# A change to a kernel

A Trainium2 kernel in raw Bass. Each change is traced through the code before it is run; then its result is given, and at the end why.

## The inputs

From the reference program:

~~~python
D_MODEL = 1024
BATCH = 1
SEQ = 512
DEPTH = 1
CHUNK = 64
Q_BLOCK = 2 * CHUNK
MIX_WIDTH = D_MODEL
POOL_WIDTH = MIX_WIDTH // 2
POOL_WINDOWS = (2, 4, 8, 16)
POOL_GROUP = POOL_WIDTH // len(POOL_WINDOWS)
ATTN_WIDTH = MIX_WIDTH - POOL_WIDTH
ATTN_HEADS = 8
HEAD_DIM = ATTN_WIDTH // ATTN_HEADS
IN_WIDTH = POOL_WIDTH + 3 * ATTN_WIDTH + ATTN_HEADS
PEER_HEADS = 8
PEER_KEYS = 128
PEER_EXPERTS = PEER_KEYS * PEER_KEYS
PEER_QUERY = 256
PEER_TOPK = 16
PEER_TOKEN_BLOCK = 128
EPS = 1e-6
kernel_name = "hybrid_pool_fox_peer_block"
_drawn_inputs = setup_inputs
def setup_inputs(seed: int = 0) -> dict:
    key = jax.random.key(seed)
    ks = jax.random.split(key, 16)
    f32 = jnp.float32
    nrm = lambda k, shape, s: jax.random.normal(k, shape, f32) * s
    return {
        "x": jax.random.normal(ks[0], (BATCH, SEQ, D_MODEL), f32),
        "norm1_g": 1.0 + nrm(ks[1], (DEPTH, D_MODEL), 0.02),
        "w_in": nrm(ks[2], (DEPTH, D_MODEL, IN_WIDTH), D_MODEL ** -0.5),
        "b_forget": jax.random.uniform(ks[3], (DEPTH, ATTN_HEADS), f32, 1.0, 4.0),
        "q_norm_g": 1.0 + nrm(ks[4], (DEPTH, ATTN_HEADS, HEAD_DIM), 0.02),
        "k_norm_g": 1.0 + nrm(ks[5], (DEPTH, ATTN_HEADS, HEAD_DIM), 0.02),
        "w_pool": nrm(ks[6], (DEPTH, len(POOL_WINDOWS), POOL_GROUP, POOL_GROUP), POOL_GROUP ** -0.5),
        "pool_scale": 1.0 + nrm(ks[7], (DEPTH, POOL_WIDTH), 0.02),
        "w_out": nrm(ks[8], (DEPTH, MIX_WIDTH, D_MODEL), MIX_WIDTH ** -0.5),
        "norm2_g": 1.0 + nrm(ks[9], (DEPTH, D_MODEL), 0.02),
        "w_query": nrm(ks[10], (DEPTH, D_MODEL, PEER_HEADS * PEER_QUERY), D_MODEL ** -0.5),
        "peer_sub_keys": nrm(ks[11], (DEPTH, 2, PEER_KEYS, PEER_QUERY // 2), (PEER_QUERY // 2) ** -0.5),
        "expert_u": nrm(ks[12], (DEPTH, PEER_EXPERTS, D_MODEL), D_MODEL ** -0.5),
        "expert_v": nrm(ks[13], (DEPTH, PEER_EXPERTS, D_MODEL), PEER_HEADS ** -0.5),
    }
def setup_inputs(seed=0):
    import zlib
    import numpy as np
    out = dict(_drawn_inputs(seed))
    spreads = {}
    factors = {'q_norm_g': 17.762, 'k_norm_g': 17.301, 'pool_scale': 8.341, 'norm2_g': 12.949}
    for name, (base, spread) in spreads.items():
        noise = np.random.default_rng([zlib.crc32(name.encode()), seed]).standard_normal(out[name].shape)
        drawn = base * np.exp(spread * noise) if base else spread * noise
        out[name] = __import__('jax').numpy.asarray(drawn.astype(out[name].dtype))
    for name, factor in factors.items():
        out[name] = (out[name] * factor).astype(out[name].dtype)
    return out
~~~

## The kernel

This version passes the check below. Parts that the changes do not touch are left out, as marked.

~~~python
import concourse.bass as bass
from concourse import mybir
from contextlib import ExitStack
F32 = mybir.dt.float32
F32R = mybir.dt.float32r
U32 = mybir.dt.uint32
ALU = mybir.AluOpType
ACT = mybir.ActivationFunctionType
AX = mybir.AxisListType
P = 128
T = 512
D = 1024
KD = D // P
TB = T // P
HEADS, DH = 8, 64
WINDOWS = (2, 4, 8, 16)
PH = 8
TOPK = 16
NKEY = 128
NCH = 128
# ... lines 21 to 41 stand in the diff
N_VEC = 29
def program(nc, xT, wst, vecs, consts, w_pool, keysT, uT, v, out):
    g_dram = nc.dram_tensor("gates_dram", (NCH, P, T), F32, kind="Internal").ap()
    a_dram = nc.dram_tensor("a_dram", (STORED, P, T), F32, kind="Internal").ap()
    f_dram = nc.dram_tensor("forget_dram", (HEADS, T), F32, kind="Internal").ap()
    ctx = ExitStack()
    with ctx:
        def sb(name, shape, dt=F32, where=ctx):
            return where.enter_context(nc.sbuf_tensor(name, shape, dt))
        def sem(name):
            return ctx.enter_context(nc.semaphore(name))
        cst = sb("cst", [P, N_CONST])
        vec = sb("vec", [P, N_VEC])
        x = sb("x", [P, KD, T])
        hh = sb("hh", [P, KD, T], F32R)
        hl = sb("hl", [P, KD, T], F32R)
        raw = sb("raw", [P, RAW, D])
        wh = sb("wh", [P, SPLIT, D], F32R)
        wl = sb("wl", [P, SPLIT, D], F32R)
        act_a = sb("act_a", [P, 2, T])
        norms = ExitStack()
# ... lines 63 to 69 stand in the diff
        mh = sb("mh", [P, KD, T], F32R, mixers)
        ml = sb("ml", [P, KD, T], F32R, mixers)
        qn = sb("qn", [P, 4, T], where=mixers)
        kn = sb("kn", [P, 4, T], where=mixers)
        vs = sb("vs", [P, TB, T], where=mixers)
        pr = sb("pr", [P, 2, TB, T], where=mixers)
        pT = sb("pT", [P, 2, 1280], where=mixers)
        nf = sb("nf", [P, 2, T], where=mixers)
        zc = sb("zc", [P, 2, T], where=mixers)
# ... lines 79 to 84 stand in the diff
        rsum = sb("rsum", [P, 2, TB], where=mixers)
        rrec = sb("rrec", [P, 2, TB], where=mixers)
        wp = sb("wp", [P, 4, P], where=mixers)
        mixers.close()
        retr = ExitStack()
        keys = sb("keys", [P, 2, NKEY], where=retr)
# ... lines 91 to 112 left out
        gbuf = sb("gbuf", [P, 2, NCH, P], where=gate)
# ... lines 114 to 126 left out
        bank = [ctx.enter_context(nc.psum_tensor(f"bank{i}", [P, T], F32)) for i in range(8)]
        GP = 2
        SS, PV = 2, 3
        S_BANK, PT_BANK = 4, 6
        ident = cst[:, C_ID:C_ID + P]
        iota = cst[:, C_IOTA:C_IOTA + P]
# ... lines 133 to 144 stand in the diff
        nf_in = [sem("nf_in0"), sem("nf_in1")]
        s_ready, s_masked, e_ready, p_scaled = sem("s_ready"), sem("s_masked"), sem("e_ready"), sem("p_scaled")
        pt_ready, pt_saved, pv_ready = sem("pt_ready"), sem("pt_saved"), sem("pv_ready")
        att_hi, att_lo = sem("att_hi"), sem("att_lo")
        pool_prod, pool_hi, pool_lo, x1_ready = sem("pool_prod"), sem("pool_hi"), sem("pool_lo"), sem("x1_ready")
        out_done = sem("out_done")
        sc_prod, sc_ready, sc_used = sem("sc_prod"), sem("sc_ready"), sem("sc_used")
        gd_ready, ge_ready, sel_ready = sem("gd_ready"), sem("ge_ready"), sem("sel_ready")
        tr_ready, tr_saved = sem("tr_ready"), sem("tr_saved")
        oh_ready, oh_used, gp_used, gp_stored = sem("oh_ready"), sem("oh_used"), sem("gp_used"), sem("gp_stored")
        a_out = [sem("a_out0"), sem("a_out1")]
        at_in = [sem("at_in0"), sem("at_in1")]
        w_ready, v_hi, v_lo = sem("w_ready"), sem("v_hi"), sem("v_lo")
        y_ready, y_added = sem("y_ready"), sem("y_added")
        vraw_in = [sem("vraw_in0"), sem("vraw_in1")]
        gt_in = [sem("gt_in0"), sem("gt_in1")]
        dve_done = sem("dve_done")
        stored = sem("stored")
# ... lines 163 to 178 stand in the diff
            return {"f": (f_taken, 1), "qk": (zc_ready, n - Q_W + 1), "pool": (zc_ready, n - Q_W + 1),
                    "out": (x1_ready, n - OUT_W + 1)}[kind(n)]
        SQ_QK, SQ_OUT = KD, 2 * KD
        PT_AT = ((0, 512), (512, 384), (896, 384))
        KEY_AT = (0, 512, 896, 1152)
# ... lines 184 to 194 stand in the diff
                    sp.wait_ge(f_stored, 16)
                if 9 <= n < 9 + HEADS:
                    h = n - 9
                    if h >= 2:
                        sp.wait_ge(s_masked, TB * (h - 1))
# ... lines 200 to 208 stand in the diff
                  .then_inc(raw_in[static % RAW], 16)
# ... lines 210 to 229 stand in the diff
                c, q = it * 2 + (g * STORED + j), it * 4 + (2 * g + j)
                sp.wait_ge(v_lo, q + 1)
                sp.dma_start(vraw[:, j, :], v[bass.ds(c, 1)].rearrange("a p n -> p (a n)")).then_inc(vraw_in[j], 16)
                sp.wait_ge(w_ready, q + 1)
                sp.dma_start(gt[:, j, :], g_dram[bass.ds(c, 1)].rearrange("a p n -> p (a n)")).then_inc(gt_in[j], 16)
# ... lines 235 to 250 left out
            sp.wait_ge(stored, 16)
        @block.gpsimd
        def _(pool):
            def split_lo(n, slot_raw, slot):
                pool.wait_ge(w_hi, n + 1)
                pool.tensor_tensor(wl[:, slot, :], raw[:, slot_raw, :], wh[:, slot, :].bitcast(F32), ALU.subtract)\
                    .then_inc(w_lo, 1)
# ... lines 258 to 261 left out
                    .then_inc(v_lo, 1)
            for n in range(QUERY_W):
                split_lo(n, n % RAW, n % SPLIT)
# ... lines 265 to 273 stand in the diff
            def body(it, last=False):
                for g in range(2):
                    for j in range(2):
# ... lines 277 to 284 left out
        def _(act):
            def split_hi(n, static, round_):
                act.wait_ge(raw_in[static % RAW], round_ * 16)
                if static >= SPLIT:
                    act.wait_ge(w_used, n - (SPLIT - 1))
                act.activation(wh[:, static % SPLIT, :], raw[:, static % RAW, :], ACT.Copy).then_inc(w_hi, 1)
            def square(i, src):
# ... lines 292 to 305 stand in the diff
                    if kind(n) == "f":
# ... lines 307 to 312 stand in the diff
                        z = n - Q_W
# ... lines 314 to 333 stand in the diff
                        act.wait_ge(s_masked, TB * i + b + 1)
                        act.activation(pr[:, i % 2, b, 0:(b + 1) * P], pr[:, i % 2, b, 0:(b + 1) * P], ACT.Exp,
                                       bias=nmax[:, i % 2, b:b + 1], accum_out=rsum[:, i % 2, b:b + 1])\
                           .then_inc(e_ready, 1)
                elif what == "attend":
                    for g, (at, size) in enumerate(PT_AT):
                        act.wait_ge(pt_ready, 3 * i + g + 1)
                        if i >= 2:
                            act.wait_ge(pv_ready, i - 1)
                        act.activation(pT[:, i % 2, at:at + size], bank[PT_BANK + (3 * i + g) % 2][:, 0:size],
# ... lines 344 to 373 stand in the diff
                act.wait_ge(out_done, n + (FREE_BANKS + 1 - QUERY_W))
                act.dma_start(a_dram[bass.ds(turn * 2 + j, 1)].rearrange("a p n -> p (a n)"), act_a[:, j, :])\
                   .then_inc(a_out[j], 16)
            with act.Fori(0, ROUNDS) as it:
                for k in range(ROUND_Q):
                    n = QUERY_W + 3 * k
                    rounds = it * (ROUND_W // RAW)
                    act.wait_ge(w_used, it * ROUND_W + (n + 1))
# ... lines 382 to 411 stand in the diff
                s = 2 * g + j
                act.wait_ge(vraw_in[j], it * 32 + 16 * (g + 1))
                act.wait_ge(y_ready, it * 16 + KD * (g + 1))
                act.activation(vh[:, s, :], vraw[:, j, :], ACT.Copy).then_inc(v_hi, 1)
# ... lines 416 to 429 left out
        def _(pe):
            def three(dst, ah, al, bh, bl, start, stop):
                pe.matmul(dst, ah, bh, start=start, stop=False)
                pe.matmul(dst, ah, bl, start=False, stop=False)
# ... lines 434 to 448 stand in the diff
                    for k in range(KD):
                        sum_square(k, ones, k == 0, k == KD - 1)
# ... lines 451 to 474 stand in the diff
                    pe.wait_ge(var_ready, 1 + i)
                    sum_square(SQ_QK + i, block_ones, True, True)
                elif what == "poolmix":
                    pe.wait_ge(zc_used, 9 + i)
                    if i:
# ... lines 480 to 485 stand in the diff
                    rows = slice(DH * (h % 2), DH * (h % 2) + DH)
                    pe.wait_ge(zc_used, 2 * c + 2)
                    for b in range(TB):
# ... lines 489 to 493 left out
                        pe.matmul(bank[S_BANK + n % 2][:, 0:(b + 1) * P], qn[rows, c, b * P:(b + 1) * P],
                                  kn[rows, c, 0:(b + 1) * P], start=True, stop=True).then_inc(s_ready, 1)
                elif what == "attend":
                    h = i
                    pe.wait_ge(p_scaled, TB * (h + 1))
                    for g, pieces in enumerate(([(0, b) for b in range(4)], [(1, b) for b in range(1, 4)],
# ... lines 500 to 503 left out
                        for at, (key, b) in enumerate(pieces):
                            last = pe.transpose(bank[PT_BANK + n % 2][:, at * P:(at + 1) * P],
                                                pr[:, h % 2, b, key * P:(key + 1) * P], ident)
                        last.then_inc(pt_ready, 1)
                    pe.wait_ge(pt_saved, 3 * h + 3)
                    if h:
                        pe.wait_ge(att_lo, h)
                    for key in range(TB):
                        size = (TB - key) * P
                        last = pe.matmul(bank[PV][:, key * P:T], vs[:, key, (h // 2) * P:(h // 2 + 1) * P],
                                         pT[:, h % 2, KEY_AT[key]:KEY_AT[key] + size],
                                         start=(key == 0), stop=(key == TB - 1))
# ... lines 516 to 521 stand in the diff
                pe.wait_ge(w_lo, n + 1)
# ... lines 523 to 528 stand in the diff
                    last = pe.matmul(bank[S_BANK + k % 2][:, b * P:(b + 1) * P], qh[:, k % 2, b * P:(b + 1) * P],
                                     keys[:, k % 2, :], start=True, stop=True)
                last.then_inc(sc_prod, 1)
            with pe.Fori(0, ROUNDS) as it:
                for k in range(ROUND_Q):
                    for j in range(3):
# ... lines 535 to 540 stand in the diff
                    pe.wait_ge(tr_saved, 1)
                for b in range(TB):
# ... lines 543 to 553 stand in the diff
                            last = pe.matmul(bank[GP + k % 2][:, t * P:(t + 1) * P], ohb[:, k % 2, t, :],
# ... lines 555 to 560 stand in the diff
                pe.wait_ge(v_lo, it * 4 + (FREE_V + 2 * g + 2))
                for m in range(KD):
                    pe.wait_ge(y_added, it * 16 + (KD * g + m - 3 + FREE_SUM))
                    for j in range(2):
                        s, at_ = 2 * g + j, slice(m * P, (m + 1) * P)
                        last = three(bank[4 + m % 4][:, :], vh[:, s, at_], vl[:, s, at_], Wh[:, s, :], Wl[:, s, :],
                                     j == 0, j == 1)
                    last.then_inc(y_ready, 1)
            with pe.Fori(0, BODIES) as it:
                for j in range(2):
                    turn(it * 2 + (EXP_W + j), EXP_W + j)
                down(it, 0)
                down(it, 1)
# ... lines 574 to 583 stand in the diff
                instruction.then_inc(dve_done, 1)
            def fence():
                dve.wait_ge(dve_done, base + count)
            def fence_apart():
# ... lines 588 to 595 stand in the diff
                    scale, eps = {"norm1": (1.0 / D, EPS), "norm2": (1.0 / D, EPS),
                                  "ss": (1.0, DH * EPS) if i % 2 == 0 else (1.0 / DH, EPS)}[what]
                    dve.wait_ge(sq_used, {"norm1": KD, "ss": SQ_QK + i + 1, "norm2": 3 * KD}[what])
                    fence()
# ... lines 600 to 614 stand in the diff
                    dst, g = (qn, QG) if i % 2 == 0 else (kn, KG)
                    dve.scalar_tensor_tensor(dst[:, c, :], zc[:, n % 2, :], vec[:, g + c:g + c + 1], rinv[:, :],
# ... lines 617 to 635 stand in the diff
                        dve.scalar_tensor_tensor(fg[:, 1, :], fg[:, 0, :], -1.0, fg[:, 0, :], ALU.mult, ALU.min)\
                           .then_inc(f_abs, 1)
                        dve.wait_ge(f_ln, 2)
# ... lines 639 to 645 left out
                    elif n == Q_W - 1:
                        dve.wait_ge(w_used, Q_W)
                        for b in range(TB):
                            dve.tensor_copy(vs[:, b, :], bank[S_BANK + b][:, :]).then_inc(v_saved, 1)
                    elif kd == "pool":
# ... lines 651 to 671 left out
                        dve.tensor_tensor(pm[:, 0:PAD], pm[:, 0:PAD], zc[:, z % 2, 0:PAD], ALU.subtract)\
                           .then_inc(zc_used, 1)
                    elif kd == "out":
                        m = n - OUT_W
# ... lines 676 to 687 stand in the diff
                    if h >= 2:
                        dve.wait_ge(pt_ready, 3 * (h - 1))
                    for b in range(TB):
# ... lines 691 to 703 left out
                    for b in range(TB):
                        size = (b + 1) * P
                        dve.tensor_scalar(pr[:, h % 2, b, 0:size], pr[:, h % 2, b, 0:size], rrec[:, h % 2, b:b + 1],
                                          None, ALU.mult).then_inc(p_scaled, 1)
# ... lines 708 to 715 stand in the diff
            with dve.Fori(0, ROUNDS) as it:
                base, count = it * RETRIEVE_STEPS + before, 0
                for k in range(4):
                    half = k % 2
                    kt, ku_ = kv[:, half], ku[:, half]
                    s = sc[:, k]
                    dve.wait_ge(sc_ready, it * ROUND_Q + (FREE_BANKS + k + 1))
# ... lines 723 to 842 left out
RETRIEVE_STEPS = 2 * (2 * (4 + 8 + 4 + 3) + 2 + 4 + 8 + 4 + 4 + 3 + 1 + 2 + 2 + 2)
# ... lines 844 to 856 left out
def kernel(x, norm1_g, w_in, b_forget, q_norm_g, k_norm_g, w_pool, pool_scale, w_out,
# ... lines 858 to 861 left out
    a = {n: np.asarray(v) for n, v in dict(x=x, n1=norm1_g, wi=w_in, bf=b_forget, qg=q_norm_g, kg=k_norm_g,
                                           wp=w_pool, ps=pool_scale, wo=w_out, n2=norm2_g, wq=w_query,
                                           sk=peer_sub_keys, u=expert_u, v=expert_v).items()}
    def column_chunks(w):
        n = w.shape[1] // P
        return w.reshape(KD, P, n, P).transpose(2, 1, 0, 3).reshape(n, P, KD * P)
    wi = a["wi"][0]
    forget = np.concatenate([wi[:, 4 * T:], np.zeros((D, P - HEADS), wi.dtype)], axis=1)
# ... lines 870 to 876 stand in the diff
                   np.pad(a["bf"][0], (0, P - HEADS))[:, None]]
    ins = {
        "xT": a["x"][0].T.reshape(KD, P, T).transpose(1, 0, 2),
# ... lines 880 to 891 left out
    aps.append(nc.dram_tensor(_OUT, (P, KD, T), F32, kind="ExternalOutput").ap())
# ... lines 893 to 895 left out
~~~

## The check

Each version is built for the chip and then run in the instruction-level simulator with its race detector on. The run must end, and the outputs must be finite and agree with the reference within bounds. A version can fail by a data race, a semaphore race, a deadlock, NaN or inf, wrong values, a read of memory that it has not written, or a refusal by the build. The simulator fills memory that was never written with NaN and refuses most reads of bytes that still belong to an earlier tile. The race detector takes semaphore waits and drains, with what follows from them, as order. Queue order serves between TensorE's matmuls and transposes, except in the row-tile case below; on another engine it does not order a compute instruction's write after an earlier compute instruction's read, whatever the distance. It also counts as data races, when nothing orders them, two engines on one PSUM bank and 32-partition quadrant, reads included; two matmuls from different row tiles of one tiling mode into one bank and quadrant; and two Pool instructions in which different Q7 cores both read or both write the same 16 partitions, the cores being counted from each operand's start partition. A wait on an engine's compute instruction covers its earlier compute instructions. Most reads of SBUF or PSUM bytes last written under another tensor's name are refused, padding included.

## Change 1, to the kernel above

~~~diff
--- before.py
+++ after.py
@@ -21,21 +21,32 @@
 PAD = 16
 EPS = 1e-6
 LOWEST = -3.0e38
-V_W, Q_W = 1, 5
-POOL_W, OUT_W, QUERY_W = 13, 17, 25
-N_W = QUERY_W + 2 * PH
+VALUES = (0, 1, 3, 4)
+F_W, Q_W = 2, 5
+POOL_W, OUT_W, EARLY_W = 13, 17, 25
+UP_EARLY = 4
+QUERY_W = EARLY_W + UP_EARLY
 RAW, SPLIT = 2, 2
 ROUND_Q, ROUND_U = 4, 8
 ROUND_W = ROUND_Q + ROUND_U
 ROUNDS = 2 * PH // ROUND_Q
 UP_RETR = ROUNDS * ROUND_U
-UP_GATE = 32
-STORED = UP_RETR + UP_GATE
-GATE_W = QUERY_W + ROUNDS * ROUND_W
-EXP_W = GATE_W + UP_GATE
+SOFT_TURNS = (1, 1, 1)
+UP_SOFT = 2 * sum(SOFT_TURNS)
+UP_GATE = 16
+UP_REST = 6
+STORED = UP_EARLY + UP_RETR + UP_SOFT + UP_GATE + UP_REST
+SOFT_W = QUERY_W + ROUNDS * ROUND_W
+GATE_W = SOFT_W + UP_SOFT
+REST_W = GATE_W + UP_GATE
+EXP_W = REST_W + UP_REST
+U_LAG = SOFT_W - (UP_EARLY + UP_RETR)
 BODIES = NCH - STORED >> 1
 GROUP = 4
-GATE_TURNS = 4
+GROUPS = T // GROUP // UP_GATE
+GATE_TURNS = UP_GATE // TB // 2
+PIECES = 4
+PIECE = NCH // PIECES
 C_ID, C_MASK, C_IOTA, C_BLOCK, C_ONES, C_CNT, C_EPS = 0, 128, 256, 384, 512, 640, 704
 N_CONST = 705
 G1, G2, QG, KG, PS, BF = 0, 8, 16, 20, 24, 28
@@ -63,7 +74,6 @@
         root = sb("root", [P, T], where=norms)
         var = sb("var", [P, T], where=norms)
         rinv = sb("rinv", [P, T], where=norms)
-        newt = sb("newt", [P, T], where=norms)
         norms.close()
         slotT = sb("slotT", [P, 3, T])
         mixers = ExitStack()
@@ -79,6 +89,7 @@
         sq = sb("sq", [P, 2, T], where=mixers)
         pad = sb("pad", [P, 3, PAD + T], where=mixers)
         pm = sb("pm", [P, T], where=mixers)
+        newt = sb("newt", [P, T], where=mixers)
         fg = sb("fg", [HEADS, 3, T], where=mixers)
         rmax = sb("rmax", [P, 2, TB], where=mixers)
         nmax = sb("nmax", [P, 2, TB], where=mixers)
@@ -133,12 +144,15 @@
         block_ones = cst[:, C_BLOCK:C_BLOCK + P]
         ones = cst[:, C_ONES:C_ONES + P]
         mask = cst[:, C_MASK:C_MASK + P]
-        in_consts, in_x, in_keys = sem("in_consts"), sem("in_x"), sem("in_keys")
+        in_consts, in_pool, in_keys = sem("in_consts"), sem("in_pool"), sem("in_keys")
+        in_x = [sem(f"in_x{i}") for i in range(4)]
         raw_in = [sem(f"raw_in{i}") for i in range(RAW)]
         w_hi, w_lo, w_used = sem("w_hi"), sem("w_lo"), sem("w_used")
         sq_ready, sq_used = sem("sq_ready"), sem("sq_used")
-        var_ready, root_ready = sem("var_ready"), sem("root_ready")
+        var_ready, ln_ready, root_ready = sem("var_ready"), sem("ln_ready"), sem("root_ready")
         h_ready, h_hi, h_lo = sem("h_ready"), sem("h_hi"), sem("h_lo")
+        g_ready, g_hi, g_lo = sem("g_ready"), sem("g_hi"), sem("g_lo")
+        early_scaled, early_done = sem("early_scaled"), sem("early_done")
         zc_ready, zc_used, v_saved = sem("zc_ready"), sem("zc_used"), sem("v_saved")
         f_taken, f_abs, f_ln, f_done, f_stored = (sem("f_taken"), sem("f_abs"), sem("f_ln"), sem("f_done"),
                                                   sem("f_stored"))
@@ -163,16 +177,16 @@
         FREE_BANKS, FREE_SC, FREE_OH, FREE_A, FREE_V, FREE_W, FREE_Y, FREE_SUM = 2, 4, 2, 16, 2, 2, 2 * KD, KD
         qk = [("proj", Q_W + i) for i in range(8)]
         ss = [("ss", i) for i in range(8)]
-        stages = [("norm1", 0), ("proj", 0)] + [("proj", V_W + i) for i in range(4)]
+        stages = [("norm1", 0)] + [("proj", n) for n in range(Q_W)]
         stages += [qk[0], qk[1], ss[0], qk[2], ss[1], qk[3], ss[2], ("score", 0)]
         fill = [[qk[4], ss[3]], [qk[5], ss[4]], [qk[6], ss[5]], [qk[7], ss[6]], [ss[7], ("proj", POOL_W)],
                 [("proj", POOL_W + 1), ("poolmix", 0)], [("proj", POOL_W + 2), ("poolmix", 1)],
                 [("proj", POOL_W + 3), ("poolmix", 2)]]
         for h in range(HEADS):
             stages += [("score", h + 1)] * (h + 1 < HEADS) + fill[h] + [("attend", h)]
-        stages += [("poolmix", 3)] + [("proj", OUT_W + m) for m in range(KD)] + [("norm2", 0)]
+        stages += [("poolmix", 3)] + [("proj", OUT_W + m) for m in range(KD)] + [("norm2", 0), ("early", 0)]
         def kind(n):
-            return ("f" if n < V_W else "v" if n < Q_W else "qk" if n < POOL_W else "pool" if n < OUT_W else "out")
+            return ("f" if n == F_W else "v" if n < Q_W else "qk" if n < POOL_W else "pool" if n < OUT_W else "out")
         def bank_of(n):
             return n % 2
         def taken(n):
@@ -184,11 +198,14 @@
         block = ctx.enter_context(nc.Block())
         @block.sync
         def _(sp):
-            sp.dma_start(x[:, :, :], xT).then_inc(in_x, 16)
-            sp.dma_start(cst[:, :], consts).then_inc(in_consts, 16)
-            sp.dma_start(vec[:, :], vecs).then_inc(in_consts, 16)
-            sp.dma_start(wp[:, :, :], w_pool).then_inc(in_consts, 16)
+            for i in range(4):
+                sp.dma_start(x[:, 2 * i:2 * i + 2, :], xT[:, 2 * i:2 * i + 2, :]).then_inc(in_x[i], 16)
+                if i == 0:
+                    sp.dma_start(cst[:, :], consts).then_inc(in_consts, 16)
+                    sp.dma_start(vec[:, :], vecs).then_inc(in_consts, 16)
             for n in range(QUERY_W):
+                if n == 4:
+                    sp.dma_start(wp[:, :, :], w_pool).then_inc(in_pool, 16)
                 if n == 9:
                     sp.wait_ge(f_done, 1)
                     sp.dma_start(f_dram, fg[:, 2, :]).then_inc(f_stored, 16)
@@ -200,9 +217,8 @@
                     sp.dma_start(nf[:, h % 2, :], f_dram[h:h + 1, :].broadcast_to([P, T])).then_inc(nf_in[h % 2], 16)
                 if n >= RAW:
                     sp.wait_ge(w_lo, n - RAW + 1)
-                sp.dma_start(raw[:, n % RAW, :], wst[n]).then_inc(raw_in[n % RAW], 16)
-            sp.wait_ge(h_lo, 2 * KD)
-            sp.dma_start(keys[:, :, :], keysT).then_inc(in_keys, 16)
+                sp.dma_start(raw[:, n % RAW, :], wst[n] if n < EARLY_W else uT[n - EARLY_W])\
+                  .then_inc(raw_in[n % RAW], 16)
             def load_w(n, static, src):
                 sp.wait_ge(w_lo, n - (RAW - 1))
                 sp.dma_start(raw[:, static % RAW, :], src.rearrange("a p n -> p (a n)"))\
@@ -210,20 +226,30 @@
             with sp.Fori(0, ROUNDS) as it:
                 for k in range(ROUND_Q):
                     n = QUERY_W + 3 * k
-                    load_w(it * ROUND_W + n, n, wst[bass.ds(it * ROUND_Q + (QUERY_W + k), 1)])
+                    load_w(it * ROUND_W + n, n, wst[bass.ds(it * ROUND_Q + (EARLY_W + k), 1)])
                     for j in range(2):
-                        load_w(it * ROUND_W + (n + 1 + j), n + 1 + j, uT[bass.ds(it * ROUND_U + (2 * k + j), 1)])
+                        load_w(it * ROUND_W + (n + 1 + j), n + 1 + j, uT[bass.ds(it * ROUND_U + (UP_EARLY + 2 * k + j), 1)])
+            def load_u(n, static, row):
+                load_w(n, static, uT[bass.ds(row, 1)])
+            with sp.Fori(0, UP_SOFT // 2) as it:
+                for j in range(2):
+                    load_u(it * 2 + (SOFT_W + j), SOFT_W + j, it * 2 + (UP_EARLY + UP_RETR + j))
             for j in range(2):
-                load_w(GATE_W + j, GATE_W + j, uT[UP_RETR + j:UP_RETR + j + 1])
-            for b in range(TB):
+                load_w(GATE_W + j, GATE_W + j, uT[GATE_W + j - U_LAG:GATE_W + j - U_LAG + 1])
+            for b in range(TB + 1):
+                if b:
+                    sp.wait_ge(gp_used, FREE_BANKS + P // GROUP * b)
                 with sp.Fori(0, GATE_TURNS) as it:
                     for j in range(2):
-                        ahead = 2 * GATE_TURNS * b + j + 2
-                        load_w(it * 2 + (GATE_W + ahead), GATE_W + j, uT[bass.ds(it * 2 + (UP_RETR + ahead), 1)])
-                sp.wait_ge(gp_used, FREE_BANKS + P // GROUP * (b + 1))
-                sp.dma_start(g_dram[:, :, b * P:(b + 1) * P].rearrange("i j t -> j i t"), gbuf[:, b % 2, :, :])\
-                  .then_inc(gp_stored, 16)
-            sp.wait_ge(gp_stored, 16 * TB)
+                        n = GATE_W + 2 * GATE_TURNS * b + j + 2
+                        load_u(it * 2 + n, n, it * 2 + (n - U_LAG))
+                        if b:
+                            part, frames = bass.ds(it * (2 * PIECE) + PIECE * j, PIECE), slice((b - 1) * P, b * P)
+                            sp.dma_start(g_dram[part, :, frames].rearrange("i j t -> j i t"),
+                                         gbuf[:, (b - 1) % 2, part, :]).then_inc(gp_stored, 16)
+            for n in range(GATE_W + 2 * GATE_TURNS * (TB + 1) + 2, EXP_W + 2):
+                load_w(n, n, uT[n - U_LAG:n - U_LAG + 1])
+            sp.wait_ge(gp_stored, 16 * PIECES * TB)
             for j in range(2):
                 sp.wait_ge(a_out[j], FREE_A + 16 * (STORED // 2))
             def load_down(it, g, j):
@@ -265,9 +291,9 @@
             with pool.Fori(0, ROUNDS) as it:
                 for k in range(ROUND_W):
                     split_lo(it * ROUND_W + (QUERY_W + k), (QUERY_W + k) % RAW, (QUERY_W + k) % SPLIT)
-            with pool.Fori(0, UP_GATE // 2) as it:
+            with pool.Fori(0, (EXP_W - SOFT_W) // 2) as it:
                 for j in range(2):
-                    split_lo(it * 2 + (GATE_W + j), (GATE_W + j) % RAW, (GATE_W + j) % SPLIT)
+                    split_lo(it * 2 + (SOFT_W + j), (SOFT_W + j) % RAW, (SOFT_W + j) % SPLIT)
             for j in range(2):
                 split_lo(EXP_W + j, (EXP_W + j) % RAW, (EXP_W + j) % SPLIT)
             pool.sem_inc(v_lo, FREE_V)
@@ -292,14 +318,11 @@
                 if i >= 2:
                     act.wait_ge(sq_used, i - 1)
                 act.activation(sq[:, i % 2, :], src, ACT.Square).then_inc(sq_ready, 1)
-            act.wait_ge(in_consts, 48)
-            act.wait_ge(in_x, 16)
-            split_hi(0, 0, 1)
-            split_hi(1, 1, 1)
             roots = 0
             for what, i in stages:
                 if what == "norm1":
                     for k in range(KD):
+                        act.wait_ge(in_x[k // 2], 16)
                         square(k, x[:, k, :])
                 elif what == "proj":
                     n = i
@@ -307,6 +330,7 @@
                         act.wait_ge(f_abs, 1)
                         act.activation(fg[:, 1, :], fg[:, 1, :], ACT.Exp).then_inc(f_ln, 1)
                         act.wait_ge(f_ln, 1)
+                        act.wait_ge(in_consts, 32)
                         act.activation(fg[:, 1, :], fg[:, 1, :], ACT.Ln, bias=cst[0:HEADS, C_EPS:C_EPS + 1])\
                            .then_inc(f_ln, 1)
                     elif kind(n) in ("qk", "pool"):
@@ -314,20 +338,23 @@
                         act.wait_ge(w_used, n + 1)
                         if z >= 2:
                             act.wait_ge(zc_used, z - 1)
-                        else:
+                        elif z == 0:
                             act.wait_ge(h_lo, KD)
                         act.activation(zc[:, z % 2, :], bank[bank_of(n)][:, :], ACT.Copy).then_inc(zc_ready, 1)
                         if kind(n) == "qk":
                             act.wait_ge(zc_ready, z + 1)
                             square(SQ_QK + z, zc[:, z % 2, :])
                     elif kind(n) == "out":
-                        act.wait_ge(x1_ready, n - OUT_W + 1)
-                        square(SQ_OUT + n - OUT_W, x[:, n - OUT_W, :])
-                    if n + 2 < QUERY_W:
-                        split_hi(n + 2, n + 2, (n + 2) // RAW + 1)
+                        m = n - OUT_W
+                        act.wait_ge(x1_ready, m + 1)
+                        square(SQ_OUT + m, x[:, m, :])
+                        act.wait_ge(g_ready, m + 1)
+                        act.activation(mh[:, m, :], zc[:, m % 2, :], ACT.Copy).then_inc(g_hi, 1)
+                    split_hi(n + 2, n + 2, (n + 2) // RAW + 1)
                 elif what == "poolmix":
                     act.wait_ge(pool_prod, i + 1)
-                    act.activation(mh[:, i, :], bank[SS][:, :], ACT.Copy, scale=vec[:, PS + i:PS + i + 1])\
+                    act.wait_ge(in_consts, 32)
+                    act.activation(hh[:, i, :], bank[SS][:, :], ACT.Copy, scale=vec[:, PS + i:PS + i + 1])\
                        .then_inc(pool_hi, 1)
                 elif what == "score":
                     for b in range(TB):
@@ -344,30 +371,46 @@
                                        ACT.Copy).then_inc(pt_saved, 1)
                     rows = slice(DH * (i % 2), DH * (i % 2) + DH)
                     act.wait_ge(pv_ready, i + 1)
-                    act.activation(mh[rows, 4 + i // 2, :], bank[PV][rows, :], ACT.Copy).then_inc(att_hi, 1)
+                    act.activation(hh[rows, 4 + i // 2, :], bank[PV][rows, :], ACT.Copy).then_inc(att_hi, 1)
                 if what in ("norm1", "ss", "norm2"):
                     act.wait_ge(var_ready, roots + 1)
-                    act.activation(root[:, :], var[:, :], ACT.Sqrt).then_inc(root_ready, 1)
+                    act.activation(root[:, :], var[:, :], ACT.Ln).then_inc(ln_ready, 1)
+                    act.wait_ge(ln_ready, roots + 1)
+                    act.activation(root[:, :], root[:, :], ACT.Exp, scale=-0.5).then_inc(root_ready, 1)
                     roots += 1
                 if what in ("norm1", "norm2"):
-                    base = 0 if what == "norm1" else KD
+                    base, dst = (0, mh) if what == "norm1" else (KD, hh)
                     for k in range(KD):
+                        if what == "norm1" and k in (0, 2):
+                            split_hi(k // 2, k // 2, 1)
                         act.wait_ge(h_ready, base + k + 1)
-                        act.activation(hh[:, k, :], zc[:, k % 2, :], ACT.Copy).then_inc(h_hi, 1)
-                if what == "norm2":
-                    for n in (QUERY_W, QUERY_W + 1):
-                        split_hi(n, n, n // RAW + 1)
+                        if what == "norm2" and k == 0:
+                            act.wait_ge(w_used, EARLY_W)
+                        act.activation(dst[:, k, :], zc[:, k % 2, :], ACT.Copy).then_inc(h_hi, 1)
+                        if what == "norm2" and k in (3, 6):
+                            n = EARLY_W + k // 3 + 1
+                            split_hi(n, n, n // RAW + 1)
+                if what == "early":
+                    for j in range(2):
+                        act.sem_inc(a_out[j], FREE_A)
+                    for i in range(UP_EARLY):
+                        if i % 2 == 0:
+                            n = QUERY_W + i // 2
+                            split_hi(n, n, n // RAW + 1)
+                        act.wait_ge(early_scaled, i + 1)
+                        act.wait_ge(a_out[i % 2], 16 * (i // 2) + FREE_A)
+                        act.activation(act_a[:, i % 2, :], bank[S_BANK + i][:, :], ACT.Gelu).then_inc(early_done, 1)
+                        act.wait_ge(early_done, i + 1)
+                        act.dma_start(a_dram[i], act_a[:, i % 2, :]).then_inc(a_out[i % 2], 16)
+                    act.dma_start(keys[:, :, :], keysT).then_inc(in_keys, 16)
             act.sem_inc(out_done, FREE_BANKS)
             act.sem_inc(sc_ready, FREE_BANKS)
-            for j in range(2):
-                act.sem_inc(a_out[j], FREE_A)
             def next_hi(n, static, rounds):
                 split_hi(n + 2, static + 2, rounds + ((static + 2) // RAW + 1))
             def gelu(n, static, slot):
                 act.wait_ge(w_used, n + 1)
                 act.activation(act_a[:, slot, :], bank[static % 2][:, :], ACT.Gelu).then_inc(out_done, 1)
-            def up_stored(n, static, rounds, u, j):
-                turn = u[0]
+            def up_stored(n, static, rounds, turn, j):
                 act.wait_ge(a_out[j], turn * 16 + FREE_A)
                 gelu(n, static, j)
                 next_hi(n, static, rounds)
@@ -382,30 +425,38 @@
                     act.activation(qh[:, k % 2, :], bank[n % 2][:, :], ACT.Copy).then_inc(out_done, 1)
                     next_hi(it * ROUND_W + n, n, rounds)
                     for j in range(2):
-                        up_stored(it * ROUND_W + (n + 1 + j), n + 1 + j, rounds, (it * (ROUND_U // 2) + k,), j)
+                        up_stored(it * ROUND_W + (n + 1 + j), n + 1 + j, rounds, it * (ROUND_U // 2) + (UP_EARLY // 2 + k), j)
                     act.wait_ge(sc_prod, it * ROUND_Q + (k + 1))
                     act.wait_ge(sc_used, it * ROUND_Q + (k + 1))
                     act.activation(sc[:, k, :, :].rearrange("p b k -> p (b k)"), bank[S_BANK + k % 2][:, :], ACT.Copy)\
                        .then_inc(sc_ready, 1)
+            def ups_stored(first, turns):
+                with act.Fori(0, turns) as it:
+                    for j in range(2):
+                        up_stored(it * 2 + (first + j), first + j, it, it + (first - U_LAG) // 2, j)
+            ups_stored(SOFT_W, SOFT_TURNS[0])
             act.wait_ge(gd_ready, 1)
             act.activation(ge[:, :, :, :], best[:, :, :, :], ACT.Exp).then_inc(ge_ready, 1)
+            ups_stored(SOFT_W + 2 * SOFT_TURNS[0], SOFT_TURNS[1])
             for a in range(3):
                 act.wait_ge(tr_ready, a + 1)
                 act.activation(slotT[:, a, :], bank[PT_BANK + a % 2][:, :], ACT.Copy).then_inc(tr_saved, 1)
+            ups_stored(SOFT_W + 2 * sum(SOFT_TURNS[:2]), SOFT_TURNS[2])
             act.sem_inc(gp_used, FREE_BANKS)
             for b in range(TB):
                 if b >= 2:
-                    act.wait_ge(gp_stored, 16 * (b - 1))
+                    act.wait_ge(gp_stored, 16 * PIECES * (b - 1))
                 with act.Fori(0, GATE_TURNS) as it:
                     for j in range(2):
-                        for k in range(4):
-                            group = 4 * j + k
-                            act.wait_ge(oh_used, it * 8 + (FREE_OH + 32 * b + group + 1))
-                            act.activation(gbuf[:, b % 2, :, bass.ds(it * 32 + GROUP * group, GROUP)],
+                        for k in range(GROUPS):
+                            group = GROUPS * j + k
+                            act.wait_ge(oh_used, it * (2 * GROUPS) + (FREE_OH + P // GROUP * b + group + 1))
+                            act.activation(gbuf[:, b % 2, :, bass.ds(it * (2 * GROUPS * GROUP) + GROUP * group, GROUP)],
                                            bank[GP + k % 2][:, :].rearrange("j (t i) -> j i t", t=GROUP), ACT.Copy)\
                                .then_inc(gp_used, 1)
-                        n = GATE_W + 8 * b + j
-                        up_stored(it * 2 + n, n, it, (it + (UP_RETR // 2 + GATE_TURNS * b),), j)
+                        n = GATE_W + 2 * GATE_TURNS * b + j
+                        up_stored(it * 2 + n, n, it, it + (n - j - U_LAG) // 2, j)
+            ups_stored(REST_W, UP_REST // 2)
             for j in range(2):
                 act.wait_ge(a_out[j], FREE_A + 16 * (STORED // 2))
             def split_v(it, g, j):
@@ -434,15 +485,15 @@
                 return pe.matmul(dst, al, bh, start=False, stop=stop)
             def project(dst, s, right_h, right_l, between=None):
                 for k in range(KD):
-                    if between is not None and k % 2:
-                        between(k // 2)
+                    if between is not None:
+                        between(k)
                     last = three(dst, wh[:, s, k * P:(k + 1) * P], wl[:, s, k * P:(k + 1) * P],
                                  right_h[:, k, :], right_l[:, k, :], k == 0, k == KD - 1)
                 last.then_inc(w_used, 1)
             def sum_square(i, weights, start, stop):
                 pe.wait_ge(sq_ready, i + 1)
                 pe.matmul(bank[SS][:, :], weights, sq[:, i % 2, :], start=start, stop=stop).then_inc(sq_used, 1)
-            pe.wait_ge(in_consts, 48)
+            pe.wait_ge(in_consts, 32)
             last_in_bank = {}
             for what, i in stages:
                 if what == "norm1":
@@ -451,24 +502,26 @@
                 elif what == "proj":
                     n, kd = i, kind(i)
                     pe.wait_ge(w_lo, n + 1)
-                    if n == 0:
-                        pe.wait_ge(h_lo, KD)
                     if kd == "v":
+                        pair = VALUES.index(n)
+                        pe.wait_ge(h_lo, 2 * pair + 2)
                         for b in range(TB):
                             for kk in range(2):
-                                k = 2 * (n - V_W) + kk
+                                k = 2 * pair + kk
                                 at, w = slice(b * P, (b + 1) * P), slice(kk * T, (kk + 1) * T)
-                                last = three(bank[S_BANK + b][:, :], hh[:, k, at], hl[:, k, at],
+                                last = three(bank[S_BANK + b][:, :], mh[:, k, at], ml[:, k, at],
                                              wh[:, n % SPLIT, w], wl[:, n % SPLIT, w], k == 0, k == KD - 1)
                         last.then_inc(w_used, 1)
                         continue
                     if bank_of(n) in last_in_bank:
                         pe.wait_ge(*taken(last_in_bank[bank_of(n)]))
                     last_in_bank[bank_of(n)] = n
+                    if n == F_W:
+                        pe.wait_ge(h_lo, KD)
                     if n == OUT_W:
                         pe.wait_ge(att_lo, HEADS)
                         pe.wait_ge(pool_lo, 4)
-                    project(bank[bank_of(n)][:, :], n % SPLIT, *((mh, ml) if kd == "out" else (hh, hl)))
+                    project(bank[bank_of(n)][:, :], n % SPLIT, *((hh, hl) if kd == "out" else (mh, ml)))
                     if n > OUT_W:
                         sum_square(SQ_OUT + n - OUT_W - 1, ones, n == OUT_W + 1, False)
                 elif what == "ss":
@@ -480,6 +533,7 @@
                         pe.wait_ge(pool_lo, i)
                     else:
                         pe.wait_ge(var_ready, 9)
+                        pe.wait_ge(in_pool, 16)
                     pe.matmul(bank[SS][:, :], wp[:, i, :], pm[:, :], start=True, stop=True).then_inc(pool_prod, 1)
                 elif what == "score":
                     h, c = i, i // 2
@@ -516,6 +570,11 @@
                     last.then_inc(pv_ready, 1)
                 elif what == "norm2":
                     sum_square(SQ_OUT + KD - 1, ones, False, True)
+                elif what == "early":
+                    for i in range(UP_EARLY):
+                        pe.wait_ge(w_lo, EARLY_W + i + 1)
+                        project(bank[S_BANK + i][:, :], (EARLY_W + i) % SPLIT, mh, ml,
+                                (lambda k: pe.wait_ge(g_lo, k + 1)) if i == 0 else None)
             pe.wait_ge(h_lo, 2 * KD)
             pe.wait_ge(in_keys, 16)
             def turn(n, static, between=None):
@@ -523,6 +582,7 @@
                 pe.wait_ge(out_done, n + (1 - QUERY_W))
                 project(bank[static % 2][:, :], static % SPLIT, hh, hl, between)
             def scores(it, k):
+                pe.wait_ge(early_done, UP_EARLY)
                 pe.wait_ge(out_done, it * ROUND_W + (FREE_BANKS + 3 * k + 1))
                 pe.wait_ge(sc_ready, it * ROUND_Q + (k + 1))
                 for b in range(TB):
@@ -535,6 +595,11 @@
                         n = QUERY_W + 3 * k + j
                         turn(it * ROUND_W + n, n)
                     scores(it, k)
+            def turns(first, count):
+                with pe.Fori(0, count) as it:
+                    for j in range(2):
+                        turn(it * 2 + (first + j), first + j)
+            turns(SOFT_W, sum(SOFT_TURNS[:2]))
             pe.wait_ge(sel_ready, 1)
             for a in range(3):
                 if a == 2:
@@ -543,11 +608,12 @@
                     last = pe.transpose(bank[PT_BANK + a % 2][:, b * P:(b + 1) * P],
                                         sel[:, a, b, :, :].rearrange("p h k -> p (h k)"), ident)
                 last.then_inc(tr_ready, 1)
+            turns(SOFT_W + 2 * sum(SOFT_TURNS[:2]), SOFT_TURNS[2])
             pe.sem_inc(oh_used, FREE_OH)
-            with pe.Fori(0, T // 32) as it:
+            with pe.Fori(0, UP_GATE // 2) as it:
                 for j in range(2):
                     def frames(k):
-                        group = it * 8 + (4 * j + k)
+                        group = it * (2 * GROUPS) + (GROUPS * j + k)
                         pe.wait_ge(oh_ready, group + 1)
                         pe.wait_ge(gp_used, group + 1)
                         for t in range(GROUP):
@@ -555,6 +621,7 @@
                                              oha[:, k % 2, t, :], start=True, stop=True)
                         last.then_inc(oh_used, 1)
                     turn(it * 2 + (GATE_W + j), GATE_W + j, frames)
+            turns(REST_W, UP_REST // 2)
             pe.sem_inc(y_ready, FREE_Y)
             def down(it, g):
                 pe.wait_ge(w_ready, it * 4 + (FREE_W + 2 * g + 2))
@@ -574,10 +641,10 @@
         @block.vector
         def _(dve):
             base, count = 0, 0
-            def lo_part(dve, i, k):
-                dve.wait_ge(h_hi, i + 1)
-                dve.tensor_tensor(hl[:, k, :], zc[:, k % 2, :], hh[:, k, :].bitcast(F32), ALU.subtract)\
-                   .then_inc(h_lo, 1)
+            def lo_part(i, k, hi_done, lo_done, high, low):
+                dve.wait_ge(hi_done, i + 1)
+                dve.tensor_tensor(low[:, k, :], zc[:, k % 2, :], high[:, k, :].bitcast(F32), ALU.subtract)\
+                   .then_inc(lo_done, 1)
             def step(instruction):
                 nonlocal count
                 count += 1
@@ -588,8 +655,9 @@
                 dve.drain()
             for i in range(3):
                 step(dve.memset(pad[:, i, 0:PAD], 0.0))
-            dve.wait_ge(in_consts, 48)
-            dve.wait_ge(in_x, 16)
+            dve.wait_ge(in_consts, 32)
+            for i in range(4):
+                dve.wait_ge(in_x[i], 16)
             roots = 0
             for what, i in stages:
                 if what in ("norm1", "ss", "norm2"):
@@ -600,15 +668,13 @@
                     dve.tensor_scalar(var[:, :], bank[SS][:, :], scale, eps, ALU.mult, ALU.add).then_inc(var_ready, 1)
                     dve.wait_ge(root_ready, roots + 1)
                     roots += 1
-                    step(dve.reciprocal(rinv[:, :], root[:, :]))
-                    fence()
-                    step(dve.tensor_tensor(newt[:, :], rinv[:, :], rinv[:, :], ALU.mult))
+                    step(dve.tensor_tensor(newt[:, :], root[:, :], root[:, :], ALU.mult))
                     fence()
                     step(dve.tensor_tensor(newt[:, :], newt[:, :], var[:, :], ALU.mult))
                     fence()
                     step(dve.tensor_scalar(newt[:, :], newt[:, :], -0.5, 1.5, ALU.mult, ALU.add))
                     fence()
-                    step(dve.tensor_tensor(rinv[:, :], newt[:, :], rinv[:, :], ALU.mult))
+                    step(dve.tensor_tensor(rinv[:, :], newt[:, :], root[:, :], ALU.mult))
                     fence()
                 if what == "ss":
                     n, c = i, i // 2
@@ -617,19 +683,26 @@
                                              ALU.mult, ALU.mult).then_inc(zc_used, 1)
                     dve.wait_ge(zc_used, i + 1)
                 elif what in ("norm1", "norm2"):
-                    first, g = (0, G1) if what == "norm1" else (KD, G2)
+                    first, g, high, low = (0, G1, mh, ml) if what == "norm1" else (KD, G2, hh, hl)
                     for k in range(KD):
-                        if first + k >= 2 and k >= 2:
+                        if k >= 2:
                             dve.wait_ge(h_lo, first + k - 1)
+                        elif first:
+                            dve.wait_ge(g_lo, KD)
                         dve.scalar_tensor_tensor(zc[:, k % 2, :], x[:, k, :], vec[:, g + k:g + k + 1], rinv[:, :],
                                                  ALU.mult, ALU.mult).then_inc(h_ready, 1)
                         if k:
-                            lo_part(dve, first + k - 1, k - 1)
-                    lo_part(dve, first + KD - 1, KD - 1)
+                            lo_part(first + k - 1, k - 1, h_hi, h_lo, high, low)
+                    lo_part(first + KD - 1, KD - 1, h_hi, h_lo, high, low)
+                elif what == "early":
+                    for i in range(UP_EARLY):
+                        dve.wait_ge(w_used, EARLY_W + i + 1)
+                        dve.tensor_tensor(bank[S_BANK + i][:, :], bank[S_BANK + i][:, :], rinv[:, :], ALU.mult)\
+                           .then_inc(early_scaled, 1)
                 elif what == "proj":
                     n, kd = i, kind(i)
                     if kd == "f":
-                        dve.wait_ge(w_used, 1)
+                        dve.wait_ge(w_used, F_W + 1)
                         dve.tensor_scalar(fg[:, 0, :], bank[bank_of(n)][0:HEADS, :], vec[0:HEADS, BF:BF + 1], None,
                                           ALU.add).then_inc(f_taken, 1)
                         dve.wait_ge(f_taken, 1)
@@ -676,12 +749,18 @@
                         dve.wait_ge(w_used, n + 1)
                         dve.tensor_tensor(x[:, m, :], x[:, m, :], bank[bank_of(n)][:, :], ALU.add)\
                            .then_inc(x1_ready, 1)
-                        if m == KD - 1:
-                            dve.wait_ge(x1_ready, KD)
+                        if m == 0:
+                            dve.wait_ge(zc_used, 12)
+                        if m >= 2:
+                            dve.wait_ge(g_lo, m - 1)
+                        dve.wait_ge(x1_ready, m + 1)
+                        dve.tensor_scalar(zc[:, m % 2, :], x[:, m, :], vec[:, G2 + m:G2 + m + 1], None, ALU.mult)\
+                           .then_inc(g_ready, 1)
+                        lo_part(m, m, g_hi, g_lo, mh, ml)
                 elif what == "poolmix":
                     dve.wait_ge(pool_hi, i + 1)
-                    dve.scalar_tensor_tensor(ml[:, i, :], bank[SS][:, :], vec[:, PS + i:PS + i + 1],
-                                             mh[:, i, :].bitcast(F32), ALU.mult, ALU.subtract).then_inc(pool_lo, 1)
+                    dve.scalar_tensor_tensor(hl[:, i, :], bank[SS][:, :], vec[:, PS + i:PS + i + 1],
+                                             hh[:, i, :].bitcast(F32), ALU.mult, ALU.subtract).then_inc(pool_lo, 1)
                 elif what == "score":
                     h = i
                     dve.wait_ge(nf_in[h % 2], 16 * (h // 2 + 1))
@@ -708,8 +787,8 @@
                 elif what == "attend":
                     rows = slice(DH * (i % 2), DH * (i % 2) + DH)
                     dve.wait_ge(att_hi, i + 1)
-                    dve.tensor_tensor(ml[rows, 4 + i // 2, :], bank[PV][rows, :],
-                                      mh[rows, 4 + i // 2, :].bitcast(F32), ALU.subtract).then_inc(att_lo, 1)
+                    dve.tensor_tensor(hl[rows, 4 + i // 2, :], bank[PV][rows, :],
+                                      hh[rows, 4 + i // 2, :].bitcast(F32), ALU.subtract).then_inc(att_lo, 1)
             dve.sem_inc(sc_used, FREE_SC)
             fence()
             before = count
@@ -870,7 +949,7 @@
     cols = column_chunks(wi[:, :4 * T])
     values = wi[:, 3 * T:4 * T].reshape(4, 2, P, T).transpose(0, 2, 1, 3).reshape(4, P, 2 * T)
     qk = [cols[o + c] for c in range(4) for o in (4, 8)]
-    wst = np.concatenate([column_chunks(forget), values, np.stack(qk), cols[0:4], column_chunks(a["wo"][0]),
+    wst = np.concatenate([values[:2], column_chunks(forget), values[2:], np.stack(qk), cols[0:4], column_chunks(a["wo"][0]),
                           column_chunks(a["wq"][0])])
     per_channel = [a["n1"][0].reshape(8, P).T, a["n2"][0].reshape(8, P).T, a["qg"][0].reshape(4, P).T,
                    a["kg"][0].reshape(4, P).T, a["ps"][0].reshape(4, P).T,
~~~

### Trace

1. Hunks in order.
- Constants: QUERY_W=29, EARLY_W=25, SOFT_W=77, GATE_W=83, REST_W=99, EXP_W=105, U_LAG=41, STORED=64, BODIES=32, GROUPS=8, GATE_TURNS=2, PIECE=32.
- `newt` moves from `norms` to `mixers`.
- New semaphores: `in_pool`, `in_x[0..3]`, `ln_ready`, `g_ready/g_hi/g_lo`, `early_scaled/early_done`.
- Stage `early` is added, and the forget chunk becomes n=2.
- SP: split x load, late `wp`, `keys` load removed, `g_dram` stored in 4 pieces per block on `gp_stored`.
- Pool: longer split loop.
- ACT: Ln/Exp root, `mh`/`hh` roles swapped, `early` Gelu, `keys` load, `ups_stored`.
- PE: per-pair waits, `early` projects into banks 4..7, `between(k)` for every k.
- DVE: generic `lo_part`, no reciprocal, g-split in `out`, in-place PSUM scale.
- Host: `wst` reordered.

2. Chunk counts. SP loads 0..28, 29..76 and 77..82, then 83 and 84. The b loop gives n=85+4b+j+2it for b=0..4, so 85..104, and the tail `range(105,107)` follows. Pool splits 0..28, 29..76, 77..104 and 105,106. The ACT `split_hi` order is 0, 1, then 2..26 from proj, 27 (k=3), 28 (k=6: 25+2+1), 29 and 30 in `early`, then n+2. All three agree. The uT row n−41 is 36 at n=77 and 64 at n=105, which equals STORED.

3. Startup deadlock? PE n=0 waits `h_lo`≥2 and n=1 waits ≥4. n=2 waits `h_lo`≥8 and needs `split_hi(2)`, which waits `w_used`≥1, met by n=0. At norm2, `split_hi(27)` waits `w_used`≥26 and `split_hi(28)` waits ≥27. PE `early` i=0 needs `w_lo`≥26 and `g_lo`≥1..8, all from `out` stages, and i=1 needs `w_lo`≥27. No cycle forms. Bank 0 is written by n=2, and n=6 waits `f_taken` through `taken`. Bank 1 is first used at n=5.

4. Root. ACT waits `var_ready`, writes Ln, waits `ln_ready`, then runs Exp in place. The previous DVE reads of `root` precede `fence()`, which precedes the next `var` write. `var` ≥ eps > 0, so Ln is finite. The Newton step y(1.5−0.5·var·y²) is correct for y≈var^−0.5. `RETRIEVE_STEPS` is unaffected, since `before = count` absorbs the missing step. `newt` is used only through norm2.

5. `zc` at z=1 lost `h_lo`≥8 on ACT. The z=0 wait precedes it on the same sequencer, so it is covered.

6. `out` stage, `zc[:, m%2]` write. m=0 waits `zc_used`≥12, and ACT's last `zc` copy precedes that. For m≥2, `g_lo`≥m−1 covers the `lo_part` and, through `g_hi`, the ACT copy of m−2. Writes to `mh[:, m]` follow `x1_ready`≥m+1, which follows `w_used`≥18, so every projection reading `mh` (n≤16) is finished. PE reads `hh`/`hl` after `att_lo`≥8 and `pool_lo`≥4. norm2 overwrites `hh` after `w_used`≥25, and `hl` after `h_hi`. norm2's `zc` writes wait `g_lo`≥8.

7. `early` banks 4..7. Is PE's write ordered after the readers? ACT's last `pT` copy is covered by `pt_saved`≥24 on PE. DVE's score reads are covered by `p_scaled`≥32. DVE scales after `w_used`≥26+i, with one PSUM input and an fp32 write, both legal. ACT's Gelu follows `early_scaled`. PE's reuse in `scores` waits `early_done`≥4. Mathematically, rinv[t]·Σ u·x·g equals the normalised projection.

8. `a_out` in `early`: +16 initially, i=0,1 wait 16, and i=2,3 wait 32. Retrieval turn 2 waits 48, which matches two stores. The last turn is (99−41)/2+2=31, so the final count is 16+16·32, equal to `FREE_A + 16*(STORED//2)`. `out_done` offsets stay relative to QUERY_W.

9. `keys` aliasing. The old load followed `h_lo`≥16. The new one follows `early_done`≥4, which follows `early_scaled`≥4. That follows DVE's `lo_part` instructions in norm2 and `w_used`≥29, so all reads of `mh`/`ml` have ended. The other retrieval buffers alias `mixers` too. `qh` is written after `w_used`≥30. PE waits `in_keys`. DVE retrieval follows `sc_ready`. These accesses are ordered.

10. Gate groups: 8 trips × 2 × 8 = 128 groups. ACT waits `oh_used`≥16it+2+32b+group+1, and the columns 64it+4·group reach 127. Deadlock? For b=1, SP waits `gp_used`≥34, the end of block 0. Block 0 runs turns 83..86, whose `next_hi` needs chunks up to 88, which were loaded at b=0. ACT's groups come before `up_stored`, so block b's last groups need only earlier loads. In SP b=1, load 89 waits `w_lo`≥88, which is available. No cycle forms.

11. `gp_stored`. SP b=1 issues four DMAs for block 0. SP b=2 starts after `gp_used`≥66 and issues block 1 on the same semaphore. SP never waits on `gp_stored` between blocks. ACT at b=2 waits `gp_stored`≥64 before overwriting `gbuf[:, 0]`. Can block-1 pieces contribute to that 64? SP's first block-1 piece follows load 93, which waits `w_lo`≥92. That needs `split_hi(91)`, issued by `next_hi` of turn 89 in ACT b=1. Nothing makes the piece wait for ACT passing its b=2 wait. So block-0 piece 3 and block-1 piece 0 may both be in flight while ACT waits for 64. The Trainium skill, "DMA: Bandwidth & Descriptors", states that with two DMAs sharing a semaphore a later one's completions can fill the count, and that completion is not FIFO per issuing engine.

12. Does the passing version have the same shape? There, store b followed `gp_used`≥2+32(b+1). ACT at b=2 waited for 16 while store 1, triggered by the end of block 1, could also be in flight, with no printed wait on `gp_stored` between them. A possible transitive order came from the intervening loads: `raw_in` waits on later DMAs from the same queue. In the old code, eight loads lay between stores 0 and 1, and store 1 waited on `w_lo` values derived from loads issued after store 0.

13. The same test on the new code. The SP order is load 89, piece 0, load 90, piece 1, load 91, piece 2, load 92, piece 3, wait `gp_used`≥66, load 93 (wait `w_lo`≥92), block-1 piece 0. `w_lo`≥92 implies load 91 completed, which was issued before pieces 2 and 3. `gp_used`≥66 implies turn 89's `next_hi` (chunk 91) at most, since turn 90 follows the last groups. Pieces 2 and 3 therefore have no completion known before block-1 piece 0 issues, even if a later load's completion were counted as covering earlier DMAs. The old code had that cover and the new code lacks it. The wait for 64 can be met by pieces 0, 1, 2 plus block-1 piece 0, with piece 3 still reading `gbuf[:, 0, 96:128]`. ACT b=3's wait for 128 has the same gap against block 2.

14. Timing. ACT reaches its wait right after turn 90's `up_stored`, about when SP issues block-1 piece 0. Each piece is 2 MiB in 512 B runs, so overlap of outstanding stores is plausible.

15. Weighing. Counts, banks, aliases and arithmetic close. The open item is the `gp_stored` wait of 64, which increments from two different blocks can meet. It would show as a semaphore race first, and possibly as a data race on `gbuf`. The old code's related pattern passed, so a pass remains possible if the detector orders same-queue completions. The forecast is a semaphore race.

Verdict before the run: it fails with a semaphore race (chance of passing: 42 in 100).

### Result

The version failed with a semaphore race.

~~~text
SemaphoreRace: Activation (I-2126) waits for semaphore $160 gp_stored >= 64, which can be met by SP (I-380) (incremented it to 64) and also by SP (I-417) (incremented it to 80): on hardware the wait may pass after either.
~~~

## Trying a fix

Step 11 found it: Activation's `gp_stored >= 64` on $160 is the b=2 wait; SP I-380 is a block-0 piece reaching 64, I-417 block 1's first, reaching 80. One semaphore per `gbuf` slot keeps neighbouring blocks apart; the b=3 wait and SP's final wait follow suit.

~~~diff
--- before.py
+++ after.py
@@ -166,5 +166,6 @@
         gd_ready, ge_ready, sel_ready = sem("gd_ready"), sem("ge_ready"), sem("sel_ready")
         tr_ready, tr_saved = sem("tr_ready"), sem("tr_saved")
-        oh_ready, oh_used, gp_used, gp_stored = sem("oh_ready"), sem("oh_used"), sem("gp_used"), sem("gp_stored")
+        oh_ready, oh_used, gp_used = sem("oh_ready"), sem("oh_used"), sem("gp_used")
+        gp_stored = [sem("gp_stored0"), sem("gp_stored1")]
         a_out = [sem("a_out0"), sem("a_out1")]
         at_in = [sem("at_in0"), sem("at_in1")]
@@ -247,8 +248,9 @@
                             part, frames = bass.ds(it * (2 * PIECE) + PIECE * j, PIECE), slice((b - 1) * P, b * P)
                             sp.dma_start(g_dram[part, :, frames].rearrange("i j t -> j i t"),
-                                         gbuf[:, (b - 1) % 2, part, :]).then_inc(gp_stored, 16)
+                                         gbuf[:, (b - 1) % 2, part, :]).then_inc(gp_stored[(b - 1) % 2], 16)
             for n in range(GATE_W + 2 * GATE_TURNS * (TB + 1) + 2, EXP_W + 2):
                 load_w(n, n, uT[n - U_LAG:n - U_LAG + 1])
-            sp.wait_ge(gp_stored, 16 * PIECES * TB)
+            for j in range(2):
+                sp.wait_ge(gp_stored[j], 16 * PIECES * (TB // 2))
             for j in range(2):
                 sp.wait_ge(a_out[j], FREE_A + 16 * (STORED // 2))
@@ -446,5 +448,5 @@
             for b in range(TB):
                 if b >= 2:
-                    act.wait_ge(gp_stored, 16 * PIECES * (b - 1))
+                    act.wait_ge(gp_stored[b % 2], 16 * PIECES * (b // 2))
                 with act.Fori(0, GATE_TURNS) as it:
                     for j in range(2):
~~~

Each slot's 64 now comes from the four pieces of one block. Block 2's pieces follow `gp_used` >= 98 and block 3's >= 130, both after Activation's wait on that slot, so they cannot fill it. SP's last waits take 128 on each, all eight pieces. One semaphore is added and the order of issue is unchanged, so no deadlock is added. A different fault hidden behind the first, in the later down projection, is the remaining risk. Chance of passing: 86 in 100.

The patched version passed the check.

The run confirms that the patched version passes this check, with the semaphore race gone; it was not run on a chip. The patch cures the fault: each of Activation's two waits now counts the pieces of one block alone. It keeps the four-piece stores and their places among the loads, and adds one semaphore. The b=3 wait and SP's final waits were changed in the same patch, so no run tests them alone.

## Why change 1 failed

The rule comes from the Trainium skill, "DMA: Bandwidth & Descriptors": where DMAs in flight share a semaphore, a later one's engine completions can fill the count. A chip could be harmed too, since ACT's first copy spans all 128 chunks while piece 3 may still be reading.

Before the change, some of the loads issued after store 0 were known to be complete before store 1 was issued. This likely protected it, since that page says an engine's increment lands after its earlier writes.

The trace in hindsight. Steps 11 and 13 decided it, with the right semaphore, the right count and the right issue order. Step 1 is false in one point, without bearing on the verdict: it says "Pool: longer split loop", but `(EXP_W - SOFT_W) // 2` gives 14 trips where the old `UP_GATE // 2` gave 16.

Steps 7 and 9 rested partly on left-out lines, namely DVE's score reads and the retrieval buffers.

The result settles step 15's doubt: the detector did not order the two named increments. The second gap, the b=3 wait for 128, was not reported. The patched version lacks it, waiting there for 64 on `gp_stored[1]`.

To carry over. For each wait on a semaphore that several DMAs raise, list every DMA on that semaphore that the wait does not count. Such a DMA is safe if its increment is ordered after the wait, or after the increments that the wait counts. If it is ordered after neither, the count can be reached while a counted DMA is still in flight, and does not show that the slot is free.
